# A change to a kernel

A Trainium2 kernel in Tile. Each change is traced through the code before it is run; then its result is given, and at the end why.

## The inputs

From the reference program:

~~~python
D_MODEL = 2048
BATCH = 1
SEQ = 256
DEPTH = 1
CHUNK = 64
SUB_CHUNK = 16
CONV_WIDTH = 4
GDN_HEAD_DIM = 128
GDN_HEADS = D_MODEL // (2 * GDN_HEAD_DIM)
GDN_WIDTH = GDN_HEADS * GDN_HEAD_DIM
HGRN_HEAD_DIM = 128
HGRN_VALUE_DIM = 128
HGRN_HEADS = D_MODEL // (2 * HGRN_VALUE_DIM)
HGRN_WIDTH = HGRN_HEADS * HGRN_HEAD_DIM
HGRN_V_WIDTH = HGRN_HEADS * HGRN_VALUE_DIM
D_MIX = GDN_WIDTH + HGRN_V_WIDTH
IN_PROJ_WIDTH = 4 * GDN_WIDTH + 2 * GDN_HEADS + 2 * HGRN_WIDTH + 2 * HGRN_V_WIDTH
D_FF = 4 * D_MODEL
NORM_EPS = 1e-6
L2_EPS = 1e-6
kernel_name = 'hybrid_gdn_hgrn2_block'
_drawn_inputs = setup_inputs
def setup_inputs(seed: int = 0) -> dict:
    key = jax.random.key(seed)
    ks = jax.random.split(key, 16)
    f32 = jnp.float32
    x = jax.random.normal(ks[0], (BATCH, SEQ, D_MODEL), f32)
    w_in = jax.random.normal(ks[1], (DEPTH, D_MODEL, IN_PROJ_WIDTH), f32) * D_MODEL ** -0.5
    conv_w = jax.random.normal(ks[2], (DEPTH, CONV_WIDTH, 3 * GDN_WIDTH), f32) * CONV_WIDTH ** -0.5
    gdn_a_log = jnp.log(jax.random.uniform(ks[3], (DEPTH, GDN_HEADS), f32, 1.0, 16.0))
    dt = jnp.exp(jax.random.uniform(ks[4], (DEPTH, GDN_HEADS), f32, np.log(1e-3), np.log(1e-1)))
    gdn_dt_bias = dt + jnp.log(-jnp.expm1(-dt))
    gdn_norm_w = 1.0 + 0.02 * jax.random.normal(ks[5], (DEPTH, GDN_HEAD_DIM), f32)
    hgrn_lb_logits = 0.1 * jax.random.normal(ks[6], (DEPTH + 1, HGRN_WIDTH), f32)
    hgrn_norm_w = 1.0 + 0.02 * jax.random.normal(ks[7], (DEPTH, HGRN_VALUE_DIM), f32)
    w_out = jax.random.normal(ks[8], (DEPTH, D_MIX, D_MODEL), f32) * D_MIX ** -0.5
    norm_mix_w = 1.0 + 0.02 * jax.random.normal(ks[9], (DEPTH, D_MODEL), f32)
    norm_ffn_w = 1.0 + 0.02 * jax.random.normal(ks[10], (DEPTH, D_MODEL), f32)
    w_ff1 = jax.random.normal(ks[11], (DEPTH, D_MODEL, D_FF), f32) * D_MODEL ** -0.5
    w_ff2 = jax.random.normal(ks[12], (DEPTH, D_FF, D_MODEL), f32) * D_FF ** -0.5
    norm_final_w = 1.0 + 0.02 * jax.random.normal(ks[13], (D_MODEL,), f32)
    return {'x': x, 'w_in': w_in, 'conv_w': conv_w, 'gdn_a_log': gdn_a_log,
            'gdn_dt_bias': gdn_dt_bias, 'gdn_norm_w': gdn_norm_w, 'hgrn_lb_logits': hgrn_lb_logits,
            'hgrn_norm_w': hgrn_norm_w, 'w_out': w_out, 'norm_mix_w': norm_mix_w,
            'norm_ffn_w': norm_ffn_w, 'w_ff1': w_ff1, 'w_ff2': w_ff2, 'norm_final_w': norm_final_w}
def setup_inputs(seed=0):
    import zlib
    import numpy as np
    out = dict(_drawn_inputs(seed))
    spreads = {}
    factors = {'gdn_norm_w': 20.925,
     'hgrn_lb_logits': 8.0,
     'hgrn_norm_w': 22.84,
     'norm_mix_w': 3.188,
     'norm_ffn_w': 12.027,
     'norm_final_w': 7.697}
    for name, (base, spread) in spreads.items():
        noise = np.random.default_rng([zlib.crc32(name.encode()), seed]).standard_normal(out[name].shape)
        drawn = base * np.exp(spread * noise) if base else spread * noise
        out[name] = jnp.asarray(drawn.astype(out[name].dtype))
    for name, factor in factors.items():
        out[name] = (out[name] * factor).astype(out[name].dtype)
    return out
~~~

## The kernel

This version passes the check below. Parts that the changes do not touch are left out, as marked.

~~~python
from contextlib import ExitStack
import concourse.bass as bass
import concourse.tile as tile
from concourse import mybir
from concourse._compat import with_exitstack
F32 = mybir.dt.float32
F32R = mybir.dt.float32r
AF = mybir.ActivationFunctionType
ALU = mybir.AluOpType
AX = mybir.AxisListType
PSUM = bass.MemoryType.PSUM
DRAM = bass.MemoryType.DRAM
P = 128
T = 256
D = 2048
KT = D // P
DFF = 8192
NH = 8
CH = 64
EPS = 1e-6
NKEEP = 130
LEVELS = (32, 16, 8, 4, 2)
NL = len(LEVELS)
NM = NL + 1
_CONST_COLS = {}
def _constants():
# ... lines 27 to 29 left out
    same = (i // CH) == (j // CH)
# ... lines 31 to 54 left out
    }
    at, cols = 0, []
    for name, v in parts.items():
        _CONST_COLS[name] = (at, at + v.shape[1])
        at += v.shape[1]
        cols.append(np.asarray(v, np.float32))
    return np.ascontiguousarray(np.concatenate(cols, 1))
RB, UB, MXB = 2, 1, 2
SOLVE_AT, INVERT_AT = 9, 7
@with_exitstack
def hybrid_block(ctx: ExitStack, tc: tile.TileContext, x, xt, w_in, w_ab, params, w_out, w_ff1, w_ff2,
                 norm_final_w, consts, out):
    nc = tc.nc
    PE, ACT, DVE, POOL, SP = nc.tensor, nc.scalar, nc.vector, nc.gpsimd, nc.sync
    def view(ap, off, dims):
        return bass.AP(ap.tensor, ap.offset + off, [list(ap.ap[0])] + [list(d) for d in dims])
    nc.scalar.preload_act_table_set("natural_log_exp_and_others")
    cpool = ctx.enter_context(tc.tile_pool(name="cpool", bufs=1))
    wpool = ctx.enter_context(tc.tile_pool(name="wpool", bufs=3))
    spool = ctx.enter_context(tc.tile_pool(name="spool", bufs=3))
    bpool = ctx.enter_context(tc.tile_pool(name="bpool", bufs=1))
    dpool = ctx.enter_context(tc.tile_pool(name="dpool", bufs=1, space=DRAM))
    psA = ctx.enter_context(tc.tile_pool(name="psA", bufs=4, space=PSUM))
    yctx = ExitStack()
    hpool = yctx.enter_context(tc.tile_pool(name="hpool", bufs=1))
    ypool = yctx.enter_context(tc.tile_pool(name="ypool", bufs=1))
    NYA = 12
    yTa = ypool.tile([P, NYA, 2 * T], F32R, tag="yT", name="yTa")
    mctx = ExitStack()
    mp = mctx.enter_context(tc.tile_pool(name="mp", bufs=1))
    psM = mctx.enter_context(tc.tile_pool(name="psM", bufs=MXB, space=PSUM))
    def wtile():
        return wpool.tile([P, 2048], F32, tag="w", name="w")
    def acc_a():
        return psA.tile([P, 512], F32, tag="acc", name="acc")
    def mx(name):
        return psM.tile([P, 512], F32, tag="mx", name=name)
    def sv(name):
        return psM.tile([P, 512], F32, tag="sv", name=name, bufs=4 - MXB)
    def split(w, n, hi=None, lo=None, pieces=1, eng=DVE):
        if hi is None:
            hi = spool.tile([P, n], F32R, tag="hi", name="hi")
            lo = spool.tile([P, n], F32R, tag="lo", name="lo")
        if pieces == 1:
            ACT.copy(hi, w)
            eng.tensor_tensor(out=lo, in0=w, in1=hi.bitcast(F32), op=ALU.subtract)
        else:
            for i in range(pieces):
                s = slice(i * n // pieces, (i + 1) * n // pieces)
                split(w[:, s], None, hi[:, s], lo[:, s], eng=eng)
        return hi, lo
    big = hpool.tile([P, 2 * D], F32, tag="h", name="big")
    x3 = big.rearrange("p (k t) -> p k t", k=KT)
    cst = cpool.tile([P, NKEEP], F32, tag="cst", name="cst")
    cst_a = mp.tile([P, consts.shape[1] - NKEEP], F32, tag="cst", name="cst_a")
    prm = cpool.tile([P, NPARAM], F32, tag="prm", name="prm")
    w_first = [wtile() for _ in range(2)]
    ACT.dma_start(prm, params)
    def load(eng, dst, src, pieces):
        for a, b in pieces:
            eng.append((dst[:, a:b], src[:, a:b]))
# ... lines 116 to 122 left out
    wab = mp.tile([P, KT, 16], F32, tag="Xt", name="wab")
    def C(name):
        a, b = _CONST_COLS[name]
        return cst[:, a:b] if b <= NKEEP else cst_a[:, a - NKEEP:b - NKEEP]
# ... lines 127 to 130 left out
    xT = bpool.tile([P, KT, 2 * T], F32R, tag="xT", name="xT")
    rB = cpool.tile([P, T], F32, tag="rB", name="rB")
    junk = mp.tile([P, 1024], F32, tag="big", name="junk")
    sums = mp.tile([P, 1024], F32, tag="u", name="sums")
    def to_T(dst, k, pt, wcol):
        ACT.activation(dst[:, k, 0:T], pt, AF.Copy, scale=wcol)
        DVE.scalar_tensor_tensor(out=dst[:, k, T:2 * T], in0=pt, scalar=wcol,
                                 in1=dst[:, k, 0:T].bitcast(F32), op0=ALU.mult, op1=ALU.subtract)
# ... lines 139 to 144 left out
    ones_r = cpool.tile([P, P], F32R, tag="ones_r", name="ones_r")
    def squares(c, after):
        t = junk if c else sums
        DVE.tensor_copy(t[:, 0:1], after)
        ACT.activation(t, big[:, c * 1024:(c + 1) * 1024], AF.Square)
        if c:
            DVE.tensor_tensor(out=sums, in0=sums, in1=junk, op=ALU.add)
        if c == 3:
            DVE.tensor_copy(ones_r[:, 0:1], after)
            DVE.tensor_copy(ones_r, ones)
    def row_scales():
        for n in (512, 256):
            DVE.tensor_tensor(out=sums[:, 0:n], in0=sums[:, 0:n], in1=sums[:, n:2 * n], op=ALU.add)
        prb = mx("prb")
        PE.matmul(prb[:, 0:T], lhsT=ones, rhs=sums[:, 0:T], start=True, stop=True)
        ACT.activation(rB, prb[:, 0:T], AF.Ln, bias=eps, scale=1.0 / D)
        ACT.activation(rB, rB, AF.Exp, scale=-0.5)
    par = cpool.tile([P, 6, NH], F32, tag="par", name="par")
    lb, oml = par[:, 0, :], par[:, 1, :]
    gnw = cpool.tile([P, 2], F32, tag="gnw", name="gnw")
    def sigmoid_parts(u, r, n):
        ACT.activation(u, r, AF.Abs)
        ACT.activation(u, u, AF.Exp, scale=-1.0)
        ACT.activation(u, u, AF.Ln, bias=1.0)
    def parameters():
        l0, l1 = cols[:, 34:42], cols[:, 42:50]
        DVE.tensor_tensor(out=par[:, 2, :], in0=l0, in1=l1, op=ALU.max)
        DVE.tensor_tensor(out=par[:, 3, :], in0=l0, in1=par[:, 2, :], op=ALU.subtract)
        DVE.tensor_tensor(out=par[:, 4, :], in0=l1, in1=par[:, 2, :], op=ALU.subtract)
        ACT.activation(par[:, 3:5, :], par[:, 3:5, :], AF.Exp)
        DVE.tensor_tensor(out=par[:, 5, :], in0=par[:, 3, :], in1=par[:, 4, :], op=ALU.add)
        DVE.reciprocal(par[:, 5, :], par[:, 5, :])
        DVE.tensor_tensor(out=lb, in0=par[:, 3, :], in1=par[:, 5, :], op=ALU.mult)
        DVE.tensor_scalar(oml, lb, -1.0, 1.0, ALU.mult, ALU.add)
        DVE.tensor_scalar(gnw[:, 0:1], cols[:, 32:33], float(P) ** -0.5, None, ALU.mult)
        DVE.tensor_copy(gnw[:, 1:2], cols[:, 33:34])
    gate = cpool.tile([P, 2, 16], F32, tag="gate", name="gate")
    nsc = cpool.tile([P, 6, NH], F32, tag="nsc", name="nsc")
    def gates():
        ab = spool.tile([P, KT, 2, 16], F32R, tag="hi", name="ab")
# ... lines 185 to 189 left out
        abt = mp.tile([32, 2 * T], F32, tag="fsq2", name="abt")
# ... lines 191 to 198 left out
        raw = mp.tile([P, 2, 16], F32, tag="raw", name="raw")
        u = mp.tile([P, 2, 16], F32, tag="gu", name="gu")
# ... lines 201 to 205 left out
        ea = mp.tile([P, NH], F32, tag="ea", name="ea")
        ACT.activation(ea, hp[:, 0, :], AF.Exp)
        sp = mp.tile([P, 2, NH], F32, tag="sp", name="sp")
# ... lines 209 to 216 left out
        def red(n, *terms):
            for i, (m, g) in enumerate(terms):
                PE.matmul(pn[:, n * NH:(n + 1) * NH], lhsT=m, rhs=g, start=(i == 0), stop=(i == len(terms) - 1))
# ... lines 220 to 229 left out
        gr = mp.tile([NH, T], F32, tag="fsq1", name="gr")
# ... lines 231 to 233 left out
    def project(base, hd, chunk, dsts):
# ... lines 235 to 268 left out
        for g in range(2):
            lot = mp.tile([P, T], F32, tag="lot", name="lot", bufs=2)
# ... lines 271 to 276 left out
    NRING = 12
    PA0 = big[:, 0:5 * 768].rearrange("p (n a t) -> p n a t", n=5, a=2)
    PA1 = mp.tile([P, 3, 2, 384], F32, tag="PA1", name="PA1")
    def PA(hd):
        return PA0[:, hd] if hd < 5 else PA1[:, hd - 5]
    V = mp.tile([P, NH, 2, P], F32, tag="V", name="V")
    SZ = mp.tile([P, NRING, T], F32, tag="SZ", name="SZ")
    scr_g = dpool.tile([NH, T], F32, tag="scr_g", name="scr_g")
    scr_a = dpool.tile([NH, 2, 4, 32, 32], F32, tag="scr_a", name="scr_a")
    HB = 16
    scr_x = dpool.tile([NH * 8, 2, HB * HB], F32, tag="scr_x", name="scr_x")
    def gdn_project(hd):
        pre = mp.tile([P, 4, T], F32, tag="gx", name="pre").rearrange("p a t -> p (a t)")[:, 0:3 * (T + 3)]
        pre = pre.rearrange("p (a t) -> p a t", a=3)
        R = mp.tile([P, 4, T], F32, tag="R", name="R", bufs=RB)
        POOL.memset(pre[:, :, 0:3], 0.0)
        project(0, hd, 0, (pre[:, 0, 3:], pre[:, 1, 3:]))
        project(0, hd, 1, (pre[:, 2, 3:], R[:, 3, :]))
        return pre, R
    def gdn_mix(hd, pre, R):
        for i in range(3):
            def wc(j):
                n = j * 24 + i * 8 + hd
                return cw[:, n:n + 1]
# ... lines 301 to 304 left out
        u = mp.tile([P, 4, T], F32, tag="u", name="u", bufs=UB)
# ... lines 306 to 315 left out
        shi = mp.tile([P, 2 * T], F32R, tag="Xn", name="shi")
        slo = mp.tile([P, 2 * T], F32R, tag="Yd", name="slo")
# ... lines 318 to 328 left out
        big2 = mp.tile([P, 1024], F32, tag="big", name="dt")
# ... lines 330 to 354 left out
    def yT(k, a, b):
        return yTa[:, k, a:b] if k < NYA else yTb[0][:, k - NYA, a:b]
    def finish_heads(h0, nh, po, sz, scale, bank):
        n = nh * T
        if h0 >= NYA and not yTb:
            yTb[0] = ypool.tile([P, 2 * NH - NYA, 2 * T], F32R, tag="yb", name="yTb")
        sq = mp.tile([P, n], F32, tag=f"fsq{nh}", name="fsq", bufs=1)
        ACT.activation(sq, po, AF.Square)
        pm = bank("pm")[:, 0:n]
        shi = mp.tile([P, n], F32R, tag="Xn" if nh == 2 else "sh", name="shi")
        slo = mp.tile([P, n], F32R, tag="Yd" if nh == 2 else "vv", name="slo")
# ... lines 366 to 375 left out
        hi, lo = src[:, hs:hs + nh, 0:T], src[:, hs:hs + nh, T:]
        split(yv, None, hi, lo)
    NB = 2 * NH
    def gdn_invert():
        X = mp.tile([P, HB, HB], F32, tag="X", name="X")
# ... lines 381 to 383 left out
        tmp = mp.tile([P, 64], F32, tag="Xt", name="Xt")
        POOL.affine_select(out=X, in_=X, compare_op=ALU.is_gt, fill=0.0, base=0, pattern=[[-1, HB], [1, HB]],
                           channel_multiplier=0)
        POOL.memset(view(X[:, 0, 0:1], 0, [[HB + 1, HB]]), 1.0)
        for j in range(HB - 1):
# ... lines 389 to 392 left out
            POOL.tensor_tensor(out=X[:, j + 1:, 0:ncol], in0=X[:, j + 1:, 0:ncol], in1=t3, op=ALU.subtract)
        POOL.affine_select(out=X, in_=X, compare_op=ALU.is_ge, fill=0.0, base=0, pattern=[[1, HB], [-1, HB]],
                           channel_multiplier=0)
        for n in range(2):
            POOL.dma_start(scr_x[:, n], X[64 * n:64 * n + 64].rearrange("p i m -> p (i m)"))
        Xq = mp.tile([P, NB, HB], F32, tag="Xt", name="Xq")
# ... lines 399 to 402 left out
    def gdn_solve(Xq):
        Xn = mp.tile([P, NB, 32], F32, tag="Xn", name="Xn")
        Yd = mp.tile([P, NB, 32], F32, tag="Yd", name="Yd")
# ... lines 406 to 415 left out
        Pm = mp.tile([P, NB, HB], F32, tag="Xt", name="Pm")
# ... lines 417 to 423 left out
        Y = ypool.tile([P, NB, P], F32, tag="yb", name="Y")
        XP = mp.tile([P, NB, 64], F32, tag="X", name="XP")
# ... lines 426 to 432 left out
        def amat(i, rows, c):
            hd, t = divmod(i, 2)
            return PA(hd)[rows, 1, t * T + c.start:t * T + c.stop]
        pP, pX = sv("pP"), sv("pX")
        Pn = Xn
        LH = [(64 * u, 64 * u + 32, slice(64 * u, 64 * u + 32), slice(64 * u + 32, 64 * u + 64)) for u in range(2)]
# ... lines 439 to 456 left out
            hs = slice(8 * half, 8 * half + 8)
            for n in range(8):
                i = 8 * half + n
                PE.matmul(pp[64:128, 64 * n:64 * n + 64], lhsT=amat(i, slice(0, 64), slice(64, 128)), rhs=X6[:, i, :],
                          start=True, stop=True, tile_position=(0, 64))
            ACT.activation(P6[64:128, hs].rearrange("p a m -> p (a m)"), pp[64:128, :], AF.Copy, scale=-1.0)
            for n in range(8):
                i = 8 * half + n
                PE.matmul(pp[0:64, 64 * n:64 * n + 64], lhsT=P6[64:128, i, :], rhs=Y[64:128, i, 64:128],
                          start=True, stop=True, tile_position=(64, 0))
            DVE.tensor_copy(Y[0:64, hs, 64:128], pp[0:64, :].rearrange("p (a m) -> p a m", m=64))
        for q in range(NH // 4):
            hs = slice(4 * q, 4 * q + 4)
            pw = sv("pw0")
            for n in range(4):
                hd = 4 * q + n
                PE.matmul(pw[:, n * P:(n + 1) * P], lhsT=Y[:, 2 * hd, :], rhs=V[:, hd, 0, :], start=True, stop=True)
            ACT.copy(V[:, hs, 0, :], pw.rearrange("p (a e) -> p a e", a=4))
            pr = sv("pr")
            for n in range(4):
                hd = 4 * q + n
                PE.matmul(pr[:, n * P:(n + 1) * P], lhsT=PA(hd)[:, 1, P:T], rhs=V[:, hd, 0, :], start=True, stop=True)
            DVE.tensor_tensor(out=V[:, hs, 1, :], in0=V[:, hs, 1, :], in1=pr.rearrange("p (a e) -> p a e", a=4),
                              op=ALU.subtract)
            pw = sv("pw1")
            for n in range(4):
                hd = 4 * q + n
                PE.matmul(pw[:, n * P:(n + 1) * P], lhsT=Y[:, 2 * hd + 1, :], rhs=V[:, hd, 1, :], start=True, stop=True)
            ACT.copy(V[:, hs, 1, :], pw.rearrange("p (a e) -> p a e", a=4))
        for pair in range(NH // 2):
            po = sv("po")
            for n in range(2):
                hd, c = 2 * pair + n, n * T
                PE.matmul(po[:, c:c + T], lhsT=V[:, hd, 0, :], rhs=PA(hd)[:, 0, 0:T], start=True, stop=False)
                PE.matmul(po[:, c + P:c + T], lhsT=V[:, hd, 1, :], rhs=PA(hd)[:, 0, T:384], start=False, stop=True)
            finish_heads(2 * pair, 2, po, SZ[:, 2 * pair:2 * pair + 2, :].rearrange("p a t -> p (a t)"), 1.0 / P, sv)
    def hgrn_project(hd):
        R = mp.tile([P, 4, T], F32, tag="R", name="R", bufs=RB)
        project(4112, hd, 0, (R[:, 0, :], R[:, 1, :]))
        project(4112, hd, 1, (R[:, 3, :], R[:, 2, :]))
        return R
    def hgrn_mix(hd, R):
        pv = mx("pvh")
        for hf in range(2):
            PE.transpose(pv[:, hf * P:(hf + 1) * P], R[:, 3, hf * P:(hf + 1) * P], ident)
        vv = mp.tile([P, 2, P], F32, tag="vv", name="vv")
        ACT.copy(vv.rearrange("p a e -> p (a e)"), pv[:, 0:T])
        u = mp.tile([P, 4, T], F32, tag="u", name="u", bufs=UB)
        sigmoid_parts(u[:, 0:3, :], R[:, 0:3, :], 3 * T)
        DVE.scalar_tensor_tensor(out=u[:, 3, :], in0=R[:, 1, :], scalar=0.0, in1=u[:, 1, :], op0=ALU.max, op1=ALU.add)
        DVE.scalar_tensor_tensor(out=u[:, 0:3, :], in0=R[:, 0:3, :], scalar=0.0, in1=u[:, 0:3, :],
                                 op0=ALU.min, op1=ALU.subtract)
        ACT.activation(u[:, 0:3, :], u[:, 0:3, :], AF.Exp)
        ACT.activation(u[:, 3, :], u[:, 3, :], AF.Exp, scale=-1.0)
        gx = mp.tile([P, 4, T], F32, tag="gx", name="gx")
        KQ, pb = gx[:, 0:2], gx[:, 2:4]
        DVE.tensor_tensor(out=KQ[:, 1, :], in0=R[:, 0, :], in1=u[:, 0, :], op=ALU.mult)
        DVE.tensor_scalar(KQ[:, 0, :], u[:, 3, :], oml[:, hd:hd + 1], None, ALU.mult)
        DVE.scalar_tensor_tensor(out=SZ[:, (NH + hd) % NRING, :], in0=R[:, 2, :], scalar=gnw[:, 1:2], in1=u[:, 2, :],
                                 op0=ALU.mult, op1=ALU.mult)
        lf = view(u, 0, [[2 * T, 2], [1, T]])
        fg = u[:, 1, :]
        DVE.tensor_scalar(fg, fg, oml[:, hd:hd + 1], lb[:, hd:hd + 1], ALU.mult, ALU.add)
        BIG = 2.0 ** 63
        DVE.tensor_scalar(lf[:, 0, :], fg, 1.0 / BIG, None, ALU.max)
        DVE.tensor_scalar(lf[:, 1, :], fg, BIG, 1.0, ALU.mult, ALU.min)
        ACT.activation(lf, lf, AF.Ln)
        POOL.tensor_tensor(out=lf[:, 0, :], in0=lf[:, 0, :], in1=lf[:, 1, :], op=ALU.add)
        b = pb[:, 1, :]
        DVE.tensor_tensor_scan(b, C("reset"), lf[:, 0, :], 0.0, ALU.mult, ALU.add)
        POOL.tensor_scalar(pb[:, 0, :], b, -1.0, None, ALU.mult)
        E = mp.tile([P, NL + 2, T], F32, tag="big", name="E")
        for n, m in enumerate(LEVELS):
            nb = T // (2 * m)
            DVE.tensor_tensor(out=E[:, n, :].rearrange("p (a s i) -> p a s i", s=2, i=m),
                               in0=view(gx, 2 * T, [[2 * m, nb], [T + m, 2], [1, m]]),
                               in1=view(gx, 3 * T + m - 1, [[2 * m, nb], [-T, 2], [0, m]]), op=ALU.add)
        bend = view(gx, 3 * T + CH - 1, [[CH, 4], [0, CH]])
        POOL.tensor_tensor(out=E[:, NL, :].rearrange("p (a t) -> p a t", t=CH), in0=bend,
                           in1=pb[:, 0, :].rearrange("p (a t) -> p a t", t=CH), op=ALU.add)
        ACT.activation(E[:, 0:NL + 1, :], E[:, 0:NL + 1, :], AF.Exp)
        ACT.activation(E[:, NL + 1, :], b, AF.Exp)
        ec = mp.tile([P, 4], F32, tag="ec", name="ec")
        POOL.memset(ec[:, 1:3], 1.0)
        ACT.activation(ec[:, 0:1], pb[:, 1, 2 * CH - 1:2 * CH], AF.Exp)
        ACT.activation(ec[:, 3:4], pb[:, 1, 3 * CH - 1:3 * CH], AF.Exp)
        for n, m in enumerate(LEVELS):
            nb = T // (2 * m)
            ev = E[:, n, :].rearrange("p (a s i) -> p a s i", s=2, i=m)
            DVE.tensor_tensor(out=ev, in0=ev, in1=view(gx, 0, [[2 * m, nb], [T + m, 2], [1, m]]), op=ALU.mult)
        DVE.tensor_tensor(out=E[:, NL:, :], in0=E[:, NL:, :], in1=KQ, op=ALU.mult)
        DVE.tensor_tensor(out=gx[:, 2], in0=KQ[:, 1], in1=fg, op=ALU.mult)
        L = mp.tile([P, 2, 2, CH], F32, tag="L", name="L")
        DVE.tensor_tensor(out=L, in0=view(E, NL * T, [[T + P, 2], [CH, 2], [1, CH]]),
                          in1=ec.rearrange("p (a c) -> p a c", a=2).unsqueeze(3).to_broadcast([P, 2, 2, CH]),
                          op=ALU.mult)
        pd, pa = mx("pd"), mx("pa")
        for n in range(1, NL + 1):
            for blk in range(8):
                t, q = divmod(blk, 4)
                s = slice(32 * blk, 32 * blk + 32)
                c = t * NM * 32 + (n - 1) * 32
                if n < NL:
                    PE.matmul(pd[32 * q:32 * q + 32, c:c + 32], lhsT=E[:, n, s], rhs=E[:, n, s], start=True, stop=True,
                              tile_position=(0, 32 * q))
                else:
                    PE.matmul(pd[32 * q:32 * q + 32, c:c + 64], lhsT=KQ[:, 0, s],
                              rhs=view(gx, T + 32 * blk, [[T, 2], [1, 32]]),
                              start=True, stop=True, tile_position=(0, 32 * q))
        for c in range(4):
            t, q = divmod(c, 2)
            o0 = t * T + 64 * q + 32
            PE.matmul(pa[64 * q:64 * q + 32, o0:o0 + 32], lhsT=E[:, 0, 64 * c:64 * c + 32],
                      rhs=E[:, 0, 64 * c + 32:64 * c + 64], start=True, stop=True, tile_position=(0, 64 * q))
        for t in range(2):
            o0 = t * T + 64
            PE.matmul(pa[0:64, o0:o0 + 64], lhsT=E[:, NL, t * P:t * P + 64],
                      rhs=E[:, NL + 1, t * P + 64:t * P + 128], start=True, stop=True)
        PE.matmul(pa[:, P:T], lhsT=L[:, 0].rearrange("p a t -> p (a t)"), rhs=L[:, 1].rearrange("p a t -> p (a t)"),
                  start=True, stop=True)
        md = pd[:, 0:2 * NM * 32].rearrange("p (t n c) -> p t n c", t=2, n=NM)
        DVE.tensor_tensor(out=md, in0=md,
                          in1=C("hmask").rearrange("p (n c) -> p n c", n=NM).unsqueeze(1).to_broadcast([P, 2, NM, 32]),
                          op=ALU.mult)
        rd = mp.tile([P, 2, 32], F32, tag="rd", name="rd")
        DVE.tensor_reduce(out=rd, in_=md.rearrange("p t n c -> p t c n"), op=ALU.add, axis=AX.X)
        A = mp.tile([P, 384], F32, tag="A", name="A")
        for t in range(2):
            POOL.tensor_tensor(out=A[:, t * T:t * T + P].rearrange("p (b c) -> p b c", b=4),
                               in0=rd[:, t, :].unsqueeze(1).to_broadcast([P, 4, 32]),
                               in1=C("blk").unsqueeze(2).to_broadcast([P, 4, 32]), op=ALU.mult)
        ACT.copy(A[:, P:T], pa[:, P:T])
        ACT.copy(view(A[0:64], 64, [[T, 2], [1, 64]]), view(pa[0:64], 64, [[T, 2], [1, 64]]))
        for q in range(2):
            r = slice(64 * q, 64 * q + 32)
            ACT.copy(view(A[r], 64 * q + 32, [[T, 2], [1, 32]]), view(pa[r], 64 * q + 32, [[T, 2], [1, 32]]))
        po = mx("poh")[:, 0:T]
        PE.matmul(po, lhsT=vv[:, 0, :], rhs=A[:, 0:T], start=True, stop=False)
        PE.matmul(po[:, P:], lhsT=vv[:, 1, :], rhs=A[:, T:384], start=False, stop=True)
        finish_heads(NH + hd, 1, po, SZ[:, (NH + hd) % NRING, :], 1.0, mx)
    st = gdn_project(0)
    parameters()
    gates()
    for n in range(2 * NH):
        if n + 1 < 2 * NH:
            nx = gdn_project(n + 1) if n + 1 < NH else hgrn_project(n + 1 - NH)
        if n == SOLVE_AT:
            gdn_solve(Xn)
        if n < NH:
            gdn_mix(n, *st)
        else:
            hgrn_mix(n - NH, st)
        if n == INVERT_AT:
            Xn = gdn_invert()
        st = nx
    mctx.close()
    psB = ctx.enter_context(tc.tile_pool(name="psB", bufs=4, space=PSUM))
    def acc_b():
        return psB.tile([P, 512], F32, tag="accb", name="accb")
    wp2 = ctx.enter_context(tc.tile_pool(name="wp2", bufs=2, side="right"))
    tq = ctx.enter_context(tc.tile_pool(name="tq", bufs=1, side="right"))
    t1 = ExitStack()
    tp = t1.enter_context(tc.tile_pool(name="tp", bufs=1, side="right"))
    pairs = [0]
    def split_pair(w):
        n = pairs[0] = pairs[0] + 1
        pool, t = (spool, "") if n % 5 < 3 else (wp2, "2")
        return split(w, None, *[pool.tile([P, 1024], F32R, tag=p + t, name=p + t) for p in ("hi", "lo")])
    KP = KT // 2
    SUMS = (2, 4, 6)
    sets = bpool.tile([P, 8192], F32R, tag="xT", name="sets")
    sets2 = tp.tile([P, 2 * 1792], F32R, tag="s2", name="sets2")
    plain = [kp for kp in range(KP) if kp not in SUMS]
    def a_plain(kp):
        n = plain.index(kp)
        return sets[:, n * 1024:(n + 1) * 1024].rearrange("p (k s) -> p k s", k=2)
    def a_sums(kp):
        t, at = (sets, 6144) if kp == SUMS[0] else (sets2, (SUMS.index(kp) - 1) * 1792)
        return t[:, at:at + 1792].rearrange("p (s n t) -> p s n t", s=2, n=7)
    h = hpool.tile([P, 2 * D], F32, tag="h", name="h").rearrange("p (f c) -> p f c", f=2)
    scr_h = dpool.tile([2, P, D], F32, tag="scr_h", name="scr_h")
    for hf in range(2):
        SP.dma_start(h[:, hf, :], x[hf * P:(hf + 1) * P, :])
    octx = ExitStack()
    op = octx.enter_context(tc.tile_pool(name="op", bufs=1))
    sqj = op.tile([P, 1024], F32, tag="sqj", name="sqj")
    fs = cpool.tile([P, 16], F32, tag="fs", name="fs")
    fills = []
    def fill(n=1):
        for _ in range(n):
            if fills:
                fills.pop(0)()
    def blocks(kp, acc):
        pt = acc()
        for kk in range(2):
            for hf in range(2):
                c = (2 * kp + kk) * P
                PE.transpose(pt[:, kk * T + hf * P:kk * T + hf * P + P], h[:, hf, c:c + P], ident)
        wc = [cols[:, 16 + 2 * kp + kk:17 + 2 * kp + kk] for kk in range(2)]
        if kp in plain:
            for kk in range(2):
                to_T(a_plain(kp), kk, pt[:, kk * T:(kk + 1) * T], wc[kk])
            return
        X = op.tile([P, 8, P], F32, tag="X", name="X", bufs=2)
        ACT.activation(view(X, P, [[-P, 2], [1, P]]), pt[:, 0:T].rearrange("p (a t) -> p a t", a=2), AF.Copy, scale=wc[0])
        ACT.activation(X[:, 2:4, :].rearrange("p a t -> p (a t)"), pt[:, T:2 * T], AF.Copy, scale=wc[1])
        DVE.tensor_tensor(out=X[:, 4], in0=X[:, 0], in1=X[:, 3], op=ALU.add)
        DVE.tensor_tensor(out=X[:, 5], in0=X[:, 4], in1=X[:, 1], op=ALU.subtract)
        DVE.tensor_tensor(out=X[:, 6], in0=X[:, 1], in1=X[:, 0], op=ALU.subtract)
        DVE.tensor_tensor(out=X[:, 7], in0=X[:, 2], in1=X[:, 5], op=ALU.subtract)
        st = a_sums(kp)
        split(X[:, 1:8], None, st[:, 0], st[:, 1])
    for nh in range(2):
        acc = (acc_a, acc_b)[nh]
        accs = [acc() for _ in range(4)]
        for kp in range(8):
            w = wtile()
            SP.dma_start(w, w_out[nh * 8 + kp])
            for kk in range(2):
                k = 2 * kp + kk
                wk = w[:, kk * 1024:(kk + 1) * 1024]
                hi, lo = split(wk, 1024) if nh == 0 else split_pair(wk)
                for hf in range(2):
                    for a, ww in ((0, hi), (T, hi), (0, lo)):
                        st = yT(k, a + hf * P, a + hf * P + P)
                        for c in range(2):
                            PE.matmul(accs[2 * hf + c], lhsT=st, rhs=ww[:, c * 512:(c + 1) * 512],
                                      start=(k == 0 and a == 0 and ww is hi), stop=(k == 2 * NH - 1 and ww is lo))
        for hf in range(2):
            for c in range(2):
                hv = h[:, hf, nh * 1024 + c * 512:nh * 1024 + (c + 1) * 512]
                DVE.tensor_tensor(out=hv, in0=accs[2 * hf + c], in1=hv, op=ALU.add)
            hv = h[:, hf, nh * 1024:(nh + 1) * 1024]
            ACT.activation(sqj, hv, AF.Square, accum_out=fs[:, 2 * hf + nh:2 * hf + nh + 1])
            SP.dma_start(scr_h[hf, :, nh * 1024:(nh + 1) * 1024], hv)
        for kp in range(nh * 4, nh * 4 + 4):
            if nh == 0:
                blocks(kp, acc)
            else:
                fills.append(lambda kp=kp: blocks(kp, acc_b))
    NF = DFF // P
    NG = NF // 2
    NGR = 8
    gt = []
    def g(kp):
        return gt[kp // (NG // 2)][:, kp % (NG // 2)]
    AT = ((1, 0), (2, 3))
    def product(dst, a, b, start, stop):
        (ah, al), (bh, bl) = a, b
        PE.matmul(dst, lhsT=ah, rhs=bh, start=start, stop=False)
        PE.matmul(dst, lhsT=al, rhs=bh, start=False, stop=False)
        PE.matmul(dst, lhsT=ah, rhs=bl, start=False, stop=stop)
    def halves(hl):
        return [[t[:, c * 512:(c + 1) * 512] for t in hl] for c in range(2)]
    def turn(ng, n, src, acc):
        half, hf = n // 2, n % 2
        pt = acc()
        for c in range(4):
            PE.transpose(pt[:, c * P:(c + 1) * P], src[:, c * P:(c + 1) * P], ident)
        kp = 4 * ng + 2 * half
        ACT.activation(view(g(kp), (0 if hf else P), [[4 * P, 2], [3 * P if hf else P, 2], [1, P]]),
                       pt.rearrange("p (a k t) -> p a k t", a=2, k=2), AF.Square)
    def plain_quad(E, A, B, first, last, n_fill=0, last3=False):
        def one(n, kk):
            hf, c = divmod(n, 2)
            product(E[n], A(kk, hf), B[kk][c], first and kk == 0, (last or last3 and n == 3) and kk == 1)
        for n, kk in [(n, kk) for n in range(4) for kk in range(2)] if last else \
                [(n, kk) for kk in range(2) for n in range(4)]:
            one(n, kk)
            if (n, kk) == (3, 0):
                fill(n_fill)
    def plain_weights(w):
        B12, B11 = halves(split_pair(w[:, 0:1024]))
        B21, B22 = halves(split_pair(w[:, 1024:2048]))
        return (B11, B12), (B21, B22)
    def sum_quad(E, M, A, w, a0, z0):
        TT = tq.tile([P, 2048], F32, tag="TT", name="TT")
        B = [w[:, c * 512:(c + 1) * 512] for c in range(4)]
        T1, T2, T4 = [TT[:, c * 512:(c + 1) * 512] for c in (0, 2, 3)]
        B21, B22 = halves(split_pair(w[:, 1024:2048]))
        DVE.tensor_tensor(out=TT[:, 0:1024].rearrange("p (a c) -> p a c", a=2), in0=view(w, 0, [[1536, 2], [1, 512]]),
                          in1=view(w, 512, [[-512, 2], [1, 512]]), op=ALU.subtract)
        B1, B3 = halves(split_pair(TT[:, 0:1024]))
        DVE.tensor_tensor(out=T2, in0=B[3], in1=T1, op=ALU.subtract)
        DVE.tensor_tensor(out=T4, in0=B[2], in1=T2, op=ALU.subtract)
        B2, B4 = halves(split_pair(TT[:, 1024:2048]))
        B11 = [tq.tile([P, 512], F32R, tag=t, name=t) for t in ("hi4", "lo4")]
        split(B[1], None, *B11)
        p1, p5, p6, p7 = M
        for dst, a, b in ((E[0], 1, B21), (E[1], 6, B22), (p5, 3, B1), (p7, 5, B3), (p6, 4, B2), (E[2], 2, B4),
                          (p1, 0, B11)):
            m = a in (0, 3, 4, 5)
            product(dst, A[a], b, a0 and m, z0 and m)
    def joins(M):
        p1, p5, p6, p7 = M
        C4 = cp.tile([P, 4, 512], F32, tag="C", name="C4")
        ACT.copy(C4[:, 0], p1)
        DVE.tensor_tensor(out=C4[:, 1], in0=p6, in1=C4[:, 0], op=ALU.add)
        DVE.tensor_tensor(out=C4[:, 2], in0=p5, in1=C4[:, 1], op=ALU.add)
        DVE.tensor_tensor(out=C4[:, 3], in0=p7, in1=C4[:, 2], op=ALU.add)
        DVE.tensor_tensor(out=C4[:, 1], in0=p7, in1=C4[:, 1], op=ALU.add)
        return C4
    c1 = ExitStack()
    for ng in range(NGR):
        bank_e, bank_m = (acc_a, acc_b) if ng % 2 == 0 else (acc_b, acc_a)
        E = [bank_e() for _ in range(4)]
        M = None
        for kp in range(KP):
            w = wtile()
            SP.dma_start(w, w_ff1[ng * KP + kp])
            if kp not in SUMS:
                st = a_plain(kp)
                plain_quad(E, lambda kk, hf: [st[:, kk, c + hf * P:c + hf * P + P] for c in (0, T)], plain_weights(w),
                           kp == 0, kp == KP - 1, 0 if kp == 0 else 2)
                if kp == 0:
                    fill(2)
                if ng == 0 and kp == 1:
                    for hf in range(2):
                        DVE.tensor_tensor(out=fs[:, 4 + hf:5 + hf], in0=fs[:, 2 * hf:2 * hf + 1],
                                          in1=fs[:, 2 * hf + 1:2 * hf + 2], op=ALU.add)
                    DVE.tensor_scalar(fs[:, 4:6], fs[:, 4:6], 1.0 / D, EPS, ALU.mult, ALU.add)
                    DVE.reciprocal(fs[:, 6:8], fs[:, 4:6])
                    octx.close()
                    yctx.close()
                    fp = ctx.enter_context(tc.tile_pool(name="fp", bufs=1))
                    gt += [fp.tile([P, NG // 2, 4 * P], F32, tag=f"g{i}", name=f"g{i}") for i in range(2)]
                    cp = c1.enter_context(tc.tile_pool(name="cp", bufs=1))
                continue
            if M is None:
                M = [bank_m() for _ in range(4)]
            st = a_sums(kp)
            sum_quad(E, M, [(st[:, 0, n, :], st[:, 1, n, :]) for n in range(7)], w, kp == SUMS[0], kp == SUMS[-1])
            if kp == SUMS[-1]:
                C4 = joins(M)
        for at, p in ((0, E[0]), (2, E[1]), (1, E[2]), (3, E[3])):
            DVE.tensor_tensor(out=C4[:, at], in0=p, in1=C4[:, at], op=ALU.add)
            ACT.activation(C4[:, at], C4[:, at], AF.Relu)
            fills.append(lambda ng=ng, at=at, src=C4[:, at], acc=bank_e: turn(ng, at, src, acc))
    t1.close()
    f2 = ctx.enter_context(tc.tile_pool(name="f2", bufs=1, side="right"))
    tail = bpool.tile([P, 8192], F32, tag="xT", name="tail")
    h, nfw, o0 = tail[:, 0:2 * D].rearrange("p (f c) -> p f c", f=2), tail[:, 2 * D:3 * D], tail[:, 3 * D:]
    for hf in range(2):
        SP.dma_start(h[:, hf, :], scr_h[hf])
    SP.dma_start(nfw, norm_final_w.unsqueeze(0).to_broadcast([P, D]))
    fin = cpool.tile([P, 12], F32, tag="fin", name="fin")
    sqf = f2.tile([P, 512], F32, tag="sqf", name="sqf")
    o = [o0, None]
    NP = 5
    DVE.memset(fin, 0.0)
    def weighted(hf, a, b):
        DVE.scalar_tensor_tensor(out=o[hf][:, a:b], in0=h[:, hf, a:b], scalar=float(D) ** 0.5, in1=nfw[:, a:b],
                                 op0=ALU.mult, op1=ALU.mult)
    def piece(hf, n, a, b, acc, with_o=True):
        hv = h[:, hf, a:b]
        DVE.scalar_tensor_tensor(out=hv, in0=acc, scalar=fs[:, 6 + hf:7 + hf], in1=hv, op0=ALU.mult, op1=ALU.add)
        ACT.activation(sqf[:, 0:b - a], hv, AF.Square, accum_out=fin[:, hf * NP + n:hf * NP + n + 1])
        if with_o:
            weighted(hf, a, b)
    def row_rstd(hf, n, last):
        s = fin[:, 2 * NP + hf:2 * NP + hf + 1]
        DVE.tensor_reduce(out=s, in_=fin[:, hf * NP:hf * NP + n], op=ALU.add, axis=AX.X)
        DVE.tensor_scalar(s, s, D * EPS, None, ALU.add)
        def go():
            r = fin[:, hf * NP + last:hf * NP + last + 1]
            DVE.tensor_tensor(out=r, in0=r, in1=s, op=ALU.add)
            POOL.tensor_tensor(out=r, in0=r, in1=C("nhalf"), op=ALU.pow)
            return r
        return go
    def scaled(hf, eng, a, b, s):
        if eng is ACT:
            ACT.activation(h[:, hf, a:b], o[hf][:, a:b], AF.Copy, scale=s)
        else:
            DVE.tensor_scalar(h[:, hf, a:b], o[hf][:, a:b], s, None, ALU.mult)
        (ACT if eng is ACT else SP).dma_start(out[0, hf * P:(hf + 1) * P, a:b], h[:, hf, a:b])
    SUMS2 = (3, 7, 10, 14, 17, 21, 24, 28)
    TAIL = 2
    KP2 = NF // 2
    def a2_plain(kp):
        gs = f2.tile([P, 2, 4, P], F32R, tag="gs", name="gs", bufs=3)
        split(g(kp).rearrange("p (n t) -> p n t", n=4), None, gs[:, 0], gs[:, 1])
        return lambda kk, hf: (gs[:, 0, AT[kk][hf]], gs[:, 1, AT[kk][hf]])
    def a2_sums(kp):
        X, S = g(kp).rearrange("p (n t) -> p n t", n=4), f2.tile([P, 4, P], F32, tag="S", name="S")
        DVE.tensor_tensor(out=S[:, 0], in0=X[:, 0], in1=X[:, 3], op=ALU.add)
        DVE.tensor_tensor(out=S[:, 1], in0=S[:, 0], in1=X[:, 1], op=ALU.subtract)
        DVE.tensor_tensor(out=S[:, 2], in0=X[:, 1], in1=X[:, 0], op=ALU.subtract)
        DVE.tensor_tensor(out=S[:, 3], in0=X[:, 2], in1=S[:, 1], op=ALU.subtract)
        st = f2.tile([P, 2, 7, P], F32R, tag="st", name="st")
        split(X[:, 1:4], None, st[:, 0, 0:3], st[:, 1, 0:3])
        split(S, None, st[:, 0, 3:7], st[:, 1, 3:7])
        return [(st[:, 0, n], st[:, 1, n]) for n in range(7)]
    def add_to_h(hf, a, part):
        hv = h[:, hf, a:a + 512]
        DVE.scalar_tensor_tensor(out=hv, in0=part, scalar=fs[:, 6 + hf:7 + hf], in1=hv, op0=ALU.mult, op1=ALU.add)
    for q in range(2):
        bank_e, bank_m = bank_m, bank_e
        E = [bank_e() for _ in range(4)]
        M = None
        held = []
        for kp in range(KP2):
            w = wtile()
            SP.dma_start(w, w_ff2[q * KP2 + kp])
            if kp in SUMS2:
                if M is None:
                    M = [bank_m() for _ in range(4)]
                sum_quad(E, M, a2_sums(kp), w, kp == SUMS2[0], kp == SUMS2[-1])
                if kp == SUMS2[-1]:
                    C4 = joins(M)
                    for n in range(4):
                        add_to_h(n % 2, q * 1024 + n // 2 * 512, C4[:, n])
                    if q == 1:
                        c1.close()
                        o[1] = ctx.enter_context(tc.tile_pool(name="op2", bufs=1)).tile([P, D], F32, tag="o1", name="o1")
                        weighted(1, 0, 1024)
                continue
            A, B = a2_plain(kp), plain_weights(w)
            if kp >= KP2 - TAIL:
                held.append((kp, A, B))
                continue
            plain_quad(E, A, B, kp == 0, False, 2 if kp == 1 else 0, q == 1 and kp == KP2 - TAIL - 1)
            if kp == 0:
                fill(2)
        def finish(n, c0=0, cols=512, bank=None):
            hf, c = divmod(n, 2)
            for kp, A, B in held:
                for kk in range(2):
                    bh, bl = B[kk][c]
                    if bank is None:
                        product(E[n], A(kk, hf), (bh, bl), False, kp == KP2 - 1 and kk == 1)
                    else:
                        product(bank, A(kk, hf), (bh[:, c0:c0 + cols], bl[:, c0:c0 + cols]),
                                kp == KP2 - TAIL and kk == 0, kp == KP2 - 1 and kk == 1)
        if q == 0:
            for n in range(4):
                finish(n)
                if n < 2:
                    piece(0, n, n * 512, n * 512 + 512, E[n])
                else:
                    piece(1, n - 2, (n - 2) * 512, (n - 2) * 512 + 512, E[n], False)
    add_to_h(1, 1536, E[3])
    for c in (2, 3):
        finish(c - 2)
        piece(0, c, c * 512, (c + 1) * 512, E[c - 2])
    s = row_rstd(0, 3, 3)()
    for c in range(4):
        scaled(0, ACT if c == 1 else DVE, c * 512, (c + 1) * 512, s)
    finish(2)
    piece(1, 2, 1024, 1536, E[2])
    for n in range(2):
        bank = bank_m()[:, 0:256]
        finish(3, n * 256, 256, bank)
        piece(1, 3 + n, 1536 + n * 256, 1792 + n * 256, bank)
        if n == 0:
            rstd_1 = row_rstd(1, 4, 4)
    s = rstd_1()
    for eng, a, b in ((ACT, 0, 512), (DVE, 768, 1408), (ACT, 512, 768), (DVE, 1408, 2048)):
        scaled(1, eng, a, b, s)
NPARAM = 162
def _laid_out(i):
    import numpy as np
    w = i["w_in"][0]
    groups = []
    for base in (0, 4112):
        v = w[:, base:base + 4096].reshape(2, 8, P, 2, 2, NH, P)
        groups.append(v.transpose(5, 3, 0, 2, 1, 4, 6).reshape(4 * NH, P, 2048))
    f1 = i["w_ff1"][0].reshape(8, 2, P, 8, 2, 512)
    f2 = i["w_ff2"][0].reshape(32, 2, P, 2, 2, 512)
    def columns(a):
        return a.reshape(-1, P).T
    params = [columns(i[n]) for n in ("norm_mix_w", "norm_ffn_w", "gdn_norm_w", "hgrn_norm_w", "hgrn_lb_logits", "conv_w")]
    params += [np.broadcast_to(i[n], (P, NH)) for n in ("gdn_a_log", "gdn_dt_bias")]
    return {
        "x": i["x"][0],
        "xt": i["x"][0].T.reshape(KT, P, T).transpose(1, 0, 2),
        "w_in": np.concatenate(groups),
        "w_ab": w[:, 4096:4112].reshape(KT, P, 16).transpose(1, 0, 2),
        "params": np.concatenate(params, 1),
        "w_out": i["w_out"][0].reshape(8, 2, P, 2, 1024).transpose(3, 0, 2, 1, 4).reshape(16, P, 2048),
        "w_ff1": np.concatenate([f1[:, kk, :, :, nb] for kk, nb in ((0, 1), (0, 0), (1, 0), (1, 1))], 3).transpose(2, 0, 1, 3)
        .reshape(64, P, 2048),
        "w_ff2": np.concatenate([f2[:, kk, :, :, nb] for kk, nb in ((0, 1), (0, 0), (1, 0), (1, 1))], 3).transpose(2, 0, 1, 3)
        .reshape(64, P, 2048),
        "norm_final_w": i["norm_final_w"],
        "consts": _constants(),
    }
def kernel(**inputs):
    import numpy as _np
    import concourse.bacc as _bacc
    import concourse.tile as _tile
    from concourse import mybir as _mybir
    from concourse.bass_utils import run_bass_kernel_spmd as _run
    nc = _bacc.Bacc("TRN2", target_bir_lowering=False, num_devices=1)
    arrays, args = {}, []
    for name, a in _laid_out({n: _np.asarray(v) for n, v in inputs.items()}).items():
        a = _np.ascontiguousarray(a)
        arrays[f"in_{name}_dram"] = a
        args.append(nc.dram_tensor(f"in_{name}_dram", a.shape, _mybir.dt.from_np(a.dtype), kind="ExternalInput").ap())
    args.append(nc.dram_tensor("out_0_dram", (1, T, D), F32, kind="ExternalOutput").ap())
    with _tile.TileContext(nc, schedule_with_timeline_sim=True) as tc:
        hybrid_block(tc, *args)
    r = _run(nc, [arrays], core_ids=[0])
    return r.results[0]["out_0_dram"]
~~~

## The check

Each version is built for the chip and then run in the instruction-level simulator with its race detector on. The run must end, and the outputs must be finite and agree with the reference within bounds. A version can fail by a data race, a semaphore race, a deadlock, NaN or inf, wrong values, a read of memory that it has not written, or a refusal by the build. The simulator fills memory that was never written with NaN and refuses most reads of bytes that still belong to an earlier tile. Tile gives a tile its slot at its first write; tiles of one tag take their slots in the order in which the code first writes them, while other ready work may be reordered; a deadlock over slots is found when the kernel is built.

## Change 1, to the kernel above

~~~diff
--- before.py
+++ after.py
@@ -623,15 +623,17 @@
         pool, t = (spool, "") if n % 5 < 3 else (wp2, "2")
         return split(w, None, *[pool.tile([P, 1024], F32R, tag=p + t, name=p + t) for p in ("hi", "lo")])
     KP = KT // 2
-    SUMS = (2, 4, 6)
+    SUMS = ((2, 4, 6), (1, 2, 4, 6))
+    WITH_SUMS = (2, 1, 4, 6)
     sets = bpool.tile([P, 8192], F32R, tag="xT", name="sets")
-    sets2 = tp.tile([P, 2 * 1792], F32R, tag="s2", name="sets2")
-    plain = [kp for kp in range(KP) if kp not in SUMS]
+    sets2 = tp.tile([P, 3 * 1792], F32R, tag="s2", name="sets2")
+    plain = [kp for kp in range(KP) if kp not in SUMS[0]]
     def a_plain(kp):
         n = plain.index(kp)
         return sets[:, n * 1024:(n + 1) * 1024].rearrange("p (k s) -> p k s", k=2)
     def a_sums(kp):
-        t, at = (sets, 6144) if kp == SUMS[0] else (sets2, (SUMS.index(kp) - 1) * 1792)
+        n = WITH_SUMS.index(kp)
+        t, at = (sets2, (n - 1) * 1792) if n else (sets, 6144)
         return t[:, at:at + 1792].rearrange("p (s n t) -> p s n t", s=2, n=7)
     h = hpool.tile([P, 2 * D], F32, tag="h", name="h").rearrange("p (f c) -> p f c", f=2)
     scr_h = dpool.tile([2, P, D], F32, tag="scr_h", name="scr_h")
@@ -656,6 +658,7 @@
         if kp in plain:
             for kk in range(2):
                 to_T(a_plain(kp), kk, pt[:, kk * T:(kk + 1) * T], wc[kk])
+        if kp not in WITH_SUMS:
             return
         X = op.tile([P, 8, P], F32, tag="X", name="X", bufs=2)
         ACT.activation(view(X, P, [[-P, 2], [1, P]]), pt[:, 0:T].rearrange("p (a t) -> p a t", a=2), AF.Copy, scale=wc[0])
@@ -761,15 +764,16 @@
         bank_e, bank_m = (acc_a, acc_b) if ng % 2 == 0 else (acc_b, acc_a)
         E = [bank_e() for _ in range(4)]
         M = None
+        with_sums = SUMS[ng % 2]
         for kp in range(KP):
             w = wtile()
             SP.dma_start(w, w_ff1[ng * KP + kp])
-            if kp not in SUMS:
+            if kp not in with_sums:
                 st = a_plain(kp)
                 plain_quad(E, lambda kk, hf: [st[:, kk, c + hf * P:c + hf * P + P] for c in (0, T)], plain_weights(w),
                            kp == 0, kp == KP - 1, 0 if kp == 0 else 2)
                 if kp == 0:
-                    fill(2)
+                    fill(4 if 1 in with_sums else 2)
                 if ng == 0 and kp == 1:
                     for hf in range(2):
                         DVE.tensor_tensor(out=fs[:, 4 + hf:5 + hf], in0=fs[:, 2 * hf:2 * hf + 1],
@@ -785,8 +789,9 @@
             if M is None:
                 M = [bank_m() for _ in range(4)]
             st = a_sums(kp)
-            sum_quad(E, M, [(st[:, 0, n, :], st[:, 1, n, :]) for n in range(7)], w, kp == SUMS[0], kp == SUMS[-1])
-            if kp == SUMS[-1]:
+            sum_quad(E, M, [(st[:, 0, n, :], st[:, 1, n, :]) for n in range(7)], w, kp == with_sums[0],
+                     kp == with_sums[-1])
+            if kp == with_sums[-1]:
                 C4 = joins(M)
         for at, p in ((0, E[0]), (2, E[1]), (1, E[2]), (3, E[3])):
             DVE.tensor_tensor(out=C4[:, at], in0=p, in1=C4[:, at], op=ALU.add)
~~~

### Trace

1. Hunks in order.
 - Constants: `SUMS` becomes a pair of tuples, `WITH_SUMS = (2, 1, 4, 6)` is new, and `sets2` (pool `tp`, tag "s2") grows from 3584 to 5376 fp32r columns. `plain` is taken from `SUMS[0]`, and `a_sums` indexes by `WITH_SUMS`.
 - `blocks`: the `return` moves from the plain branch to `if kp not in WITH_SUMS`, so kp = 1 writes both forms. It touches `pt`, op's "X" (bufs=2), `sets` and `sets2`.
 - FFN1 loop: `with_sums = SUMS[ng % 2]`, the branch test, and `fill(4 if 1 in with_sums else 2)`. It touches the banks of `acc_a`/`acc_b` and the `fills` list.
 - `sum_quad` call and `joins`: the first/last flags come from `with_sums`.

2. Indices. `plain` = [0, 1, 3, 5, 7], so `a_plain` spans columns 0 to 5119 of `sets`. `a_sums(2)` has n = 0 and uses `sets` 6144 to 7935, inside 8192. kp = 1, 4, 6 have n = 1, 2, 3, giving `sets2` starts 0, 1792, 3584 and ends 1792, 3584, 5376. The last end equals the new width, and no ranges overlap. `SUMS.index` and the bare `kp not in SUMS` are gone from the printed lines; `SUMS2` is a separate name.

3. Space. `sets2` is now 21504 bytes per partition, 7168 more. The tightest moment with `tp` open is after `fp` and `cp` open.
 - Shown `cpool` tiles: 544 + 672 + 1024 + 512 + 192 + 32 + 128 + 192 + 64 + 64 = 3424.
 - `wpool` 3 × 8192 = 24576; `spool` 3 × (4096 + 4096) = 24576; `bpool` 32768. Subtotal 85344.
 - `fp` 2 × 32768 = 65536; `cp` 8192.
 - Right side: `wp2` 16384, `tq` 8192 + 2048 + 2048 = 12288, `tp` 21504.
 - Total 209248 against about 208 KiB.
 Could an unseen `cpool` tile break the margin of about 3,600 bytes? The later `f2` pool opens where `tp` closed, beside the same residents, with 2048 + 12288 + 2048 + 7168 = 23552 bytes. That exceeds 21504 and is unchanged in the kernel that already builds, so any hidden resident fits here too. Before `yctx.close()`, the sum is 85344 + 16384 (h) + 32768 (yT, yb) + 12288 (op) + 50176 = 196960, which has room.

4. `blocks(1)` at nh = 0. It runs after `hv` columns 0 to 1023 of `h` are updated, and it transposes columns 256 to 511, all written. `to_T` fills `sets` columns 1024 to 2047; then two `ACT.activation` copies read the same `pt` into X[:, 0:4]. The view with start P and step -P puts kk = 0's first half at X[:, 1] and its second at X[:, 0], as for kp = 2. X[:, 4] to X[:, 7] are formed by DVE, and `split(X[:, 1:8], ...)` writes seven blocks of hi and lo, 1792 columns in all. Everything read in X is written first. ACT and DVE share the bank of `pt`, where the Trainium skill's PSUM page makes simultaneous access an error; the operands are ordinary tile accesses of one tensor, and Tile serializes same-bank accesses of two engines.

5. Lifetime of X. Are two slots enough for four tiles? The first writes come in order kp 1, 2, 4, 6. The tile for kp 4 takes the slot of kp 1, whose last reader is the split in the nh = 0 phase. It depends on nothing later, so no wait cycle forms. `octx.close()` stays in the plain branch at `ng == 0 and kp == 1`; for ng = 0, `with_sums` is (2, 4, 6), so that branch is entered and `fp`, `gt`, `cp` and `fs[:, 6:8]` still come into being.

6. Fills, ng = 0. The list holds blocks 4, 5, 6, 7. kp = 0: `n_fill` 0, then `fill(2)` runs 4 and 5. kp = 1: `n_fill` 2 runs 6 and 7 before `octx.close()`. M is created from `acc_b` at kp = 2, after all `pt` tiles of `acc_b`. `a_sums(4)` and `a_sums(6)` are read later than their writes. Four turns are appended at the end of ng = 0.

7. Fills, ng = 1. M now begins at kp = 1 and comes from `acc_a`, the bank function that the pending turns also use. If a turn were first written after M, it would wait for a slot that M keeps until `joins`; would that happen? kp = 0 is plain and ends with `fill(4)`, so all four turns allocate before the four M tiles. Each turn's `pt` waits for an old E slot, freed by the DVE add at the end of ng = 0, and M waits for the turns' `AF.Square` reads. The plain products of kp = 0 go to `acc_b`, freed by the previous `joins`. Later `fill(2)` calls at kp 3, 5, 7 find an empty list, which `if fills` permits.
 For ng = 2 (middle) M starts at kp = 2; two turns go at kp = 0 and two at kp = 1. For ng = 7 (last) the pattern is that of ng = 1, and its own four turns drain in FFN2 at kp 0 and 1, before `SUMS2[0]` = 3. The order holds throughout.

8. Accumulation flags. For odd ng, all four E banks get `start` at kp = 0 (`first and kk == 0`). `sum_quad` for kp = 1 then adds into E[0], E[1], E[2] without start, while p1, p5, p6, p7 get `a0` true and `z0` false. kp = 2 and 4 have neither; kp = 6 gives stop, and `joins` follows it. E stops at kp = 7, plain in both tuples. For even ng the first is kp = 2. Each product group has one bank to itself, so the bit clearing of the PSUM page cannot touch a neighbour.

9. Values. `w_ff1` is laid out by `_laid_out` in the same block order for every kp, so `sum_quad` may take kp = 1. The seven A operands come in the same order as for kp = 2, 4 and 6. Exactly one path adds kp = 1 in each ng: plain for even, sums for odd. Rounding rises slightly, from three to four of eight blocks by sums; FFN2 already uses eight of 32. The bound is not printed, so some doubt remains, though the products keep hi and lo parts.

10. Slots of the weight pairs. Odd ng now makes one more pair, so the count `pairs[0]` shifts. Does the pool choice then wait on a live tile? `n % 5 < 3` sends residues 0, 1, 2 to three `spool` slots and 3, 4 to two `wp2` slots, so pair n needs no more than the release of pair n - 5, whatever the phase. One `sum_quad` needs three live pairs, and `held` needs four; neither reaches six. For adjacent quads kp = 1 and kp = 2, the sixth pair waits for the first quad's products, which depend on nothing later. "TT", "hi4" and "lo4" with one slot wait likewise on earlier readers only.

11. Read before write of `sets2`. Columns 0 to 1791 are written by `blocks(1)` in nh = 0 and read first in ng = 1. The `tp` area may overlap the closed `mp`; Tile releases tiles on all their accessors, and no `mp` tile waits on `sets2`. Parts of `gdn_solve` and `finish_heads` are left out, but the change adds no operand there.

12. Weighing. The riskiest new access is the earlier start of M at kp = 1 of odd ng, sharing slots with the turns; `fill(4 if 1 in with_sums else 2)` closes it. Space closes against `f2`, and indices and flags agree. What is left is the small rounding increase. The forecast is that the version will pass.

Verdict before the run: it passes the check (chance of passing: 91 in 100).

### Result

The version passed the check. It also gave the right result on a Trainium2 chip.

## Why change 1 passed

A near version deadlocked:

~~~text
DeadlockException: Deadlock detected!
Tile tail_8613 (needed by I-8616, InstDMACopy from kernel.py::806) is waiting for a slot of tag 'xT' of pool 'bpool' (bufs=1); all of that tag's slots are held by sets_5147.
Tile acc_6320 (needed by I-6321, InstMatmult from kernel.py::718) is waiting for a slot of tag 'acc' (without tag= or offset=, a tile's tag is its name) of pool 'psA' (bufs=4); all of that tag's slots are held by acc_6210, acc_6211, acc_6212, acc_6213.
Tile C4_6464 (needed by I-6465, InstTensorCopy from kernel.py::756) is waiting for a slot of tag 'C' of pool 'cp' (bufs=1); all of that tag's slots are held by C4_6110.
[cut]
~~~

From that version to this one:

~~~diff
--- before.py
+++ after.py
@@ -774,5 +774,5 @@
                            kp == 0, kp == KP - 1, 0 if kp == 0 else 2)
                 if kp == 0:
-                    fill(2)
+                    fill(4 if 1 in with_sums else 2)
                 if ng == 0 and kp == 1:
                     for hf in range(2):
~~~

The weak place is the shared slots of tag "acc" when an odd `ng` runs `sum_quad` already at kp = 1. When such a group begins, the four turns of the previous group stand in `fills`, and each takes its `pt` from the same bank function as `M`. With `fill(4 if 1 in with_sums else 2)` all four `pt` tiles are first written during kp = 0, before `M = [bank_m() for _ in range(4)]` is written.

With `fill(2)`, two turns are left. kp = 1 and 2 are sums and do not fill, so the next call is in `plain_quad` at kp = 3, when `M` holds all four slots. `M` is released only after `joins`, which follows kp = 6. `joins` writes a new C4 in pool `cp` (bufs=1), whose slot the previous C4 keeps until the leftover turns have transposed it. So the turn waits for `M`, `M` for `joins`, and `joins` for the turn.

The message shows this ring: an `acc` tile needed by a matmul waits on four held slots, and C4_6464 waits for C4_6110. The `acc` tile is a turn's `pt`: counted from the hunk headers, line 718 is the `PE.transpose` in `turn`, and line 756 is the `ACT.copy` in `joins`. The wait of `tail` on `sets` follows from the stall.

The trace in hindsight. The forecast was right. Step 7 decided it, with the order of turns before `M`; it names the slot wait but not the C4 half of the ring. Step 10 stands: the `spool` residues 0, 1, 2 share three slots and 3, 4 share two, and `split(wk, 1024)` takes `spool` tiles only at nh = 0, before the pairs, so pair n needs no more than the release of pair n - 5. Its test against six is also right: five pairs fill all slots, and a sixth live pair would be the first without one. The space sum of step 3 recounts to 209248. The run settles the rounding doubt of step 9 for the check's inputs.

To carry over. When a change starts a long-held accumulator group earlier in a Tile loop, check that every deferred piece of work using the same slot tag is first written before it, above all when the group's release needs a buffer that this work still reads.
